# A change to a kernel

A Trainium2 kernel in raw Bass. Each change is traced through the code before it is run; then its result is given, and at the end why.

## The inputs

From the reference program:

~~~python
D_MODEL = 2048
BATCH = 1
SEQ = 512
DEPTH = 2
DEC_BATCH = 8
DEC_SEQ = 1
PAST_LEN = 4096
PAGE_SIZE = 128
HEAD_DIM = 128
H_HG = 4
H_ML = 6
H_RT = 6
W_HG = H_HG * HEAD_DIM
W_ML = H_ML * HEAD_DIM
W_RT = H_RT * HEAD_DIM
D_MIX = W_HG + W_ML + W_RT
CONV_W = 4
HG_CHUNK = 16
CHUNK = 64
ROPE_BASE = 10000.0
EPS = 1e-6
COL_SIZES = (W_HG, W_HG, W_HG,
             W_ML, W_ML, W_ML, H_ML, H_ML,
             W_RT, W_RT, W_RT,
             D_MIX)
N_IN = sum(COL_SIZES)
kernel_name = 'hymba_hgrn2_mlstm_retnet_step'
_drawn_inputs = setup_inputs
def setup_inputs(seed: int = 0) -> dict:
    key = jax.random.key(seed)
    ks = jax.random.split(key, 24)
    def nrm(k, shape, s):
        return s * jax.random.normal(k, shape, dtype=jnp.float32)
    return {
        'x_prompt': nrm(ks[0], (BATCH, SEQ, D_MODEL), 1.0),
        'x_sample': nrm(ks[1], (DEC_BATCH, DEC_SEQ, D_MODEL), 1.0),
        'state_hgrn': nrm(ks[2], (DEPTH, DEC_BATCH, H_HG, HEAD_DIM, HEAD_DIM), 0.5),
        'state_mlstm_C': nrm(ks[3], (DEPTH, DEC_BATCH, H_ML, HEAD_DIM, HEAD_DIM), 0.5),
        'state_mlstm_n': nrm(ks[4], (DEPTH, DEC_BATCH, H_ML, HEAD_DIM), 0.5),
        'state_mlstm_m': nrm(ks[5], (DEPTH, DEC_BATCH, H_ML), 1.0),
        'state_mlstm_conv': nrm(ks[6], (DEPTH, DEC_BATCH, CONV_W - 1, 2 * W_ML), 1.0),
        'state_ret': nrm(ks[7], (DEPTH, DEC_BATCH, H_RT, HEAD_DIM, HEAD_DIM), 0.5),
        'c_prompt': nrm(ks[8], (BATCH, D_MODEL), 1.0),
        'c_sample': nrm(ks[9], (DEC_BATCH, D_MODEL), 1.0),
        'g_norm': 1.0 + nrm(ks[10], (DEPTH, D_MODEL), 0.02),
        'w_ada': nrm(ks[11], (DEPTH, D_MODEL, 3 * D_MODEL), 0.5 * D_MODEL ** -0.5),
        'b_ada': nrm(ks[12], (DEPTH, 3 * D_MODEL), 0.02),
        'w_in': nrm(ks[13], (DEPTH, D_MODEL, N_IN), D_MODEL ** -0.5),
        'hgrn_lb': nrm(ks[14], (DEPTH, W_HG), 1.0),
        'mlstm_conv_w': nrm(ks[15], (DEPTH, CONV_W, 2 * W_ML), CONV_W ** -0.5),
        'mlstm_conv_b': nrm(ks[16], (DEPTH, 2 * W_ML), 0.02),
        'mlstm_b_i': nrm(ks[17], (DEPTH, H_ML), 0.1),
        'mlstm_b_f': jnp.linspace(3.0, 6.0, H_ML, dtype=jnp.float32)[None, :] + nrm(ks[18], (DEPTH, H_ML), 0.1),
        'mlstm_skip': 1.0 + nrm(ks[19], (DEPTH, W_ML), 0.02),
        'w_gn': 1.0 + nrm(ks[20], (DEPTH, D_MIX), 0.02),
        'w_out': nrm(ks[21], (DEPTH, D_MIX, D_MODEL), D_MIX ** -0.5),
        'g_final': 1.0 + nrm(ks[22], (D_MODEL,), 0.02),
    }
def setup_inputs(seed=0):
    import zlib
    import numpy as np
    out = dict(_drawn_inputs(seed))
    spreads = {}
    factors = {'mlstm_skip': 8.0, 'w_gn': 8.0, 'g_final': 2.826}
    for name, (base, spread) in spreads.items():
        noise = np.random.default_rng([zlib.crc32(name.encode()), seed]).standard_normal(out[name].shape)
        drawn = base * np.exp(spread * noise) if base else spread * noise
        out[name] = __import__('jax').numpy.asarray(drawn.astype(out[name].dtype))
    for name, factor in factors.items():
        out[name] = (out[name] * factor).astype(out[name].dtype)
    return out
~~~

## The kernel

This version passes the check below. Parts that the changes do not touch are left out, as marked.

~~~python
from contextlib import ExitStack
import numpy as np
import concourse.bass as bass
from concourse import mybir
F32 = mybir.dt.float32
F32R = mybir.dt.float32r
U8 = mybir.dt.uint8
ALU = mybir.AluOpType
ACT = mybir.ActivationFunctionType
P = 128
DEPTH, D, T, NS, HD = 2, 2048, 512, 8, 128
KB = D // P
# ... lines 13 to 18 stand in the diff
NH = H_HG + H_ML + H_RT
W_HG, W_ML, W_RT = H_HG * HD, H_ML * HD, H_RT * HD
# ... lines 21 to 25 left out
CONV_W = 4
PAD = CONV_W - 1
EPS = 1e-6
SCALE = HD ** -0.5
PAST = 4096
LEVELS = 7
ADA_N = 512
# ... lines 33 to 39 left out
FIRST_BLOCKS = ((0, 8), (8, 4), (12, 4))
# ... lines 41 to 44 left out
LOW_CUT = 4
# ... lines 46 to 58 left out
HC_D, HC_IN, HC_ST, HC_CD, HC_G = 0, 128, 640, 641, 645
# ... lines 60 to 63 left out
BASE = {"hg": 0, "ml": H_HG, "rt": H_HG + H_ML}
# ... lines 65 to 71 left out
def constants():
# ... lines 73 to 101 left out
    half = np.where(i < 64, -1.0, 1.0)[:, None]
    rp = np.concatenate([np.cos(ang), half * np.sin(ang)], 1).astype(f)
    return c, hc, rp, lm
def program(nc, x_prompt, x_sample, st_hg, st_c, st_n, st_m, st_conv, st_rt, c_prompt, c_sample, g_norm,
# ... lines 106 to 108 left out
    with ExitStack() as ctx:
        def sb(name, *shape, dt=F32):
            return ctx.enter_context(nc.sbuf_tensor(name, list(shape), dt))
        def sem(name):
            return ctx.enter_context(nc.semaphore(name))
        pj = ctx.enter_context(nc.psum_tensor("pj", [P, 4, 512], F32))
        mx = ctx.enter_context(nc.psum_tensor("mx", [P, 4, 512], F32))
        cst = sb("cst", P, N_CST)
# ... lines 117 to 124 stand in the diff
        wlo = sb("wlo", P, 2, KB * P, dt=F32R)
        xv = sb("xv", P, 2 * (PAD + TOK) + 3 * TOK)
        x0, x1 = xv[:, 0:PAD + TOK], xv[:, PAD + TOK:2 * (PAD + TOK)]
        v, q, k = (xv[:, 2 * PAD + m * TOK:2 * PAD + (m + 1) * TOK] for m in (2, 3, 4))
        t1, t2, t3, t4 = (sb(n, P, TOK) for n in ("t1", "t2", "t3", "t4"))
        with nc.sbuf_tensor("whi_third", [P, LEVELS * T], F32R) as third_t:
            pass
        whi_third = third_t[:, T * 2 + 384:T * 2 + 384 + KB * P]
# ... lines 133 to 140 left out
        with nc.sbuf_tensor("wlo_third", [P, KB * P], F32R) as wlo_third:
# ... lines 142 to 151 left out
        with nc.sbuf_tensor("spare_piece", [P, D], F32) as spare_t:
# ... lines 153 to 160 left out
        sm = sb("sm", P, 64)
# ... lines 162 to 182 left out
        gsb = sb("gsb", P, H_ML, NS)
        g8 = sb("g8", H_ML, 12, NS)
        g4 = sb("g4", H_ML, 4, NC)
        m6 = sb("m6", H_ML, NS)
# ... lines 187 to 192 stand in the diff
        ones = cst[:, C_ONE:C_ONE + 128]
# ... lines 194 to 207 left out
        hi_done, lo_done = sem("hi_done"), sem("lo_done")
        tile_done = sem("tile_done")
# ... lines 210 to 220 left out
        ada_taken, ada_sum = sem("ada_taken"), sem("ada_sum")
# ... lines 222 to 228 stand in the diff
                                         "conv", "ostr")}
# ... lines 230 to 271 left out
        def ada_slot(piece):
            s = piece % ADA_SLOTS
            first = 2 * ADA_N * s if s < 3 else (2 * (PAD + TOK) if s == 3 else 0)
            at = (levf if s < 3 else xv)[:, first:first + 2 * ADA_N]
# ... lines 276 to 283 left out
        def column_block(u):
            first, count = FIRST_BLOCKS[u // 2]
# ... lines 286 to 316 left out
        def _(e):
            def load(t, par, src):
                e.wait_ge(lo_done, t - 1)
                for b in range(2):
                    e.dma_start(raw[:, 2 * par + b, :].rearrange("p (k n) -> p k n", k=KB // 2),
                                src[:, b * KB // 2:(b + 1) * KB // 2, :]).then_inc(raw_in[par], 16)
# ... lines 323 to 340 left out
            def first_piece(p):
                at = piece_at[piece_slot[p]]
# ... lines 343 to 350 left out
                first, count = FIRST_BLOCKS[block]
                c0 = which * D + first * P
                src = w_ada[0].rearrange("(k p) n -> p k n", p=P)[:, ks * i:ks * (i + 1), c0:c0 + count * P]
# ... lines 354 to 367 left out
            for l in range(DEPTH):
# ... lines 369 to 378 left out
                def fetch(h):
# ... lines 380 to 383 left out
                    if kind == "ml":
                        if n:
                            e.wait_ge(as_["cvc"], n)
                        for j in range(2):
                            cs = slice(i * HD + j * W_ML, (i + 1) * HD + j * W_ML)
# ... lines 389 to 393 left out
                def store(h):
# ... lines 395 to 400 left out
                    if kind == "ml":
                        e.wait_ge(as_["cvo"], n + 1)
                        for j in range(2):
                            cs = slice(i * HD + j * W_ML, (i + 1) * HD + j * W_ML)
# ... lines 405 to 527 left out
                for n in range(2, KB):
# ... lines 529 to 541 left out
                    if n >= KB - 2 and l + 1 < DEPTH:
                        e.wait_ge(lo_done, (l + 1) * TILES - (KB - 1 - n))
# ... lines 544 to 560 left out
        def _(e):
            def low(t, par):
                e.wait_ge(hi_done, t + 1)
                if t == TILES + 2:
                    e.wait_ge(tile_done, t - 1)
                w = raw[:, 2 * par:2 * par + 2, :].rearrange("p a b -> p (a b)")
                for c in range(LOW_CUT):
                    cs = slice(c * KB * P // LOW_CUT, (c + 1) * KB * P // LOW_CUT)
                    last = e.tensor_tensor((wlo_third if t == 2 else wlo[:, par, :])[:, cs], w[:, cs], high_of(t)[:, cs].bitcast(F32), ALU.subtract)
                last.then_inc(lo_done, 1)
            def low_o(l, kb):
                e.wait_ge(o_hi, l * KB + kb + 1)
                e.tensor_tensor(hl[:, kb, :], o[:, kb, :], hh[:, kb, :].bitcast(F32), ALU.subtract).then_inc(o_lo, 1)
            for l in range(DEPTH):
# ... lines 575 to 584 left out
                for n in range(2, KB):
# ... lines 586 to 600 stand in the diff
            def turn(out, src, n):
                return e.matmul(out, src, cst[0:n, C_ID:C_ID + n], start=True, stop=True)
# ... lines 603 to 628 left out
            for l in range(DEPTH):
# ... lines 630 to 705 left out
                    block_columns(1)
# ... lines 707 to 712 stand in the diff
                        last = quarter(j % 2, part, parts=8)
                        if part == 7:
                            last.then_inc(tile_done, 1)
                        elif part % 2 and j == 3 and g % NH == NH - 1:
                            last.then_inc(z_quarter, 1)
                        for hook in hooks.get(part, ()):
# ... lines 719 to 753 stand in the diff
                        e.wait_ge(hs_ready, l * len(FIRST_BLOCKS) + firsts.index(kb) + 1)
                    e.wait_ge(h_ready, l * KB + kb + 1)
                    return [quarter(par, kb, parts=KB) for par in range(2)]
                tile_wait(t0, 0, l * NH)
                tile_wait(t0 + 1, 1, l * NH)
                if l == 0:
# ... lines 760 to 766 left out
                    e.wait_ge(lo_done, 3)
# ... lines 768 to 811 left out
                last[0].then_inc(tile_done, 1)
                last[1].then_inc(tile_done, 1)
                if l == 0:
                    for kb in range(10, KB):
                        last = third_block(kb)
                    last.then_inc(tile_done, 1)
# ... lines 818 to 828 left out
                    e.wait_ge(gsem["both"], l + 1)
# ... lines 830 to 845 left out
                def hooks_of(h):
                        kind, i, n, g, t = head_of(l, h)
                        ss, hc = ss2[:, g % 2], hc2[:, g % 2]
                        def sample_rows():
                            e.wait_ge(vs["qk"], g + 1)
                            e.wait_ge(as_["apart"], g + 1)
                            for j, at in enumerate((1, 2, 0)):
                                last = tr(mx[0:GR, 3, j * HD:(j + 1) * HD], apart[:, at, 0:GR], P)
# ... lines 854 to 859 stand in the diff
                            kw = kdec(LEVELS) if kind == "hg" else k
                            for c in range(NC):
                                tr(mx[:, 2, c * HD:(c + 1) * HD], kw[:, c * CH:(c + 1) * CH], P)
                        def rows():
# ... lines 864 to 873 left out
                            if h + 1 < NH and KINDS[h + 1] == "ml":
                                e.wait_ge(hist_in, 32 * (l * H_ML + h + 2 - FIRST_ML))
                                for j in range(2):
                                    last = tr(mx[:, 3, 384 + 24 * j:384 + 24 * j + 24], cvr[:, j, :], NS * PAD)
                            last.then_inc(ps["tr"], 1)
                        def scores():
                            e.wait_ge(vs["qk"], g + 1)
                            if h == 0:
                                e.wait_ge(taken, ht(g, 2))
                            if kind == "ml":
                                e.wait_ge(as_["cvo"], n + 1)
                                e.wait_ge(as_["dt"], n + 1)
                                e.wait_ge(vs["qd"], n + 1)
# ... lines 887 to 890 left out
                        def level_scores(vs_range):
                            def run():
                                for lv in vs_range:
# ... lines 894 to 899 stand in the diff
                                        e.wait_ge(vs["pred"], n * (LEVELS + 1) + (lv - 2))
                                    bank = (lv + 1) % 4
                                    for c in range(NC):
                                        for b in range(1 if lv + 1 == LEVELS else 2):
# ... lines 904 to 957 left out
                        def ml_conv():
                            e.wait_ge(taken, ht(g, 1))
# ... lines 960 to 998 left out
                def out_part(n, part):
                    if part == 0:
                        e.wait_ge(lo_done, t0 + 4 * NH + n + 1)
                        if n >= 2:
# ... lines 1003 to 1008 stand in the diff
                for n in range(2):
# ... lines 1010 to 1016 left out
                def out_pass(m):
                    if m == 0:
                        e.wait_ge(hi_done, t0 + 4 * NH + 3)
# ... lines 1020 to 1030 stand in the diff
                    for part in range(0 if n > 1 else 3, 3 if n == 2 else 4):
                        if n == 2:
# ... lines 1033 to 1051 left out
            def turned(i):
# ... lines 1053 to 1060 left out
                for c in range(4):
                    src = o[:, 4 * m + c, T:TOK] if b == 4 else o[:, 4 * m + c, b * P:(b + 1) * P]
                    last = tr(fin_bank(i)[0:n, c * P:(c + 1) * P], src, P)
                last.then_inc(fin_t, 1)
            def fin_sums(half):
                for b in ((0, 1), (2, 3, 4))[half]:
                    r = NS if b == 4 else P
                    for m, src in enumerate((zw, z)):
                        e.wait_ge(fin_acc, m * (half + 1) + 1)
                        last = e.matmul(mx[0:r, 3, b:b + 1], src[:, b * P:b * P + r], ones[:, 0:1], start=(m == 0), stop=(m == 1))
# ... lines 1071 to 1079 stand in the diff
            last_tile(0, range(KB)).then_inc(half_done, 1)
# ... lines 1081 to 1088 left out
            last_tile(1, range(9, KB)).then_inc(tile_done, 1)
# ... lines 1090 to 1095 left out
        def _(e):
            def act(out, in_, func, **kw):
                return e.activation(out, in_, func, **kw)
            e.preload_act_table_set("natural_log_exp_and_others")
            e.drain().then_inc(taken, 2)
# ... lines 1101 to 1111 left out
            act(o[:, :, T:TOK], mx[:, 3, 0:NS * KB].rearrange("p (k s) -> p k s", s=NS), ACT.Copy).then_inc(sct_taken, 1)
            for kb in range(KB):
                e.wait_ge(xt_ready, kb + 1)
                act(o[:, kb, 0:T], pj[:, kb % 4, :], ACT.Copy).then_inc(xt_taken, 1)
            def high(t, half, par, used=True):
                e.wait_ge(raw_in[par], half * 32)
                if used:
                    e.wait_ge(tile_done, t - 1)
                act(high_of(t), raw[:, 2 * par:2 * par + 2, :].rearrange("p a b -> p (a b)"), ACT.Copy).then_inc(hi_done, 1)
            def high_o(l, kb):
                act(hh[:, kb, :], o[:, kb, :], ACT.Copy).then_inc(o_hi, 1)
            def norm(n):
# ... lines 1124 to 1129 left out
                act(t3[:], t3[:], ACT.Exp, scale=-0.5).then_inc(rs_made, 1)
            def params(bank):
                act(prm[:], mx[:, bank, 0:N_PRM], ACT.Copy).then_inc(prm_taken, 1)
                act(bia[:], mx[:, bank, 128:128 + N_BIAS], ACT.Copy).then_inc(prm_taken, 1)
            def block_take(u):
# ... lines 1135 to 1138 left out
                act((qd, dt)[u % 2][:, 0:n], mx[:, 2 + u % 2, 0:n], ACT.Copy).then_inc(block_taken, 1)
            def ada_take(n, at, banks, before):
# ... lines 1141 to 1143 left out
                act(at[n % 2][:, 0:512], banks[:, n % 2, :], ACT.Copy).then_inc(ada_taken, 1)
            for l in range(DEPTH):
# ... lines 1146 to 1158 left out
                for kb in range(KB):
                    e.wait_ge(hn_ready, l * KB + kb + 1)
                    act(hh[:, kb, 0:T], (t1, t2)[kb % 2][:, 0:T], ACT.Identity, bias=mod[:, kb, 0:1]).then_inc(h_hi, 1)
# ... lines 1162 to 1183 left out
                    last.then_inc(gsem["both"], 1)
# ... lines 1185 to 1192 left out
                def gate_exps():
# ... lines 1194 to 1196 left out
                    act(g_floor[:, 0:T], g_floor[:, 0:T], ACT.Exp, scale=-1.0)
                    act(g4[:, 2, :], g4[:, 2, :], ACT.Exp)
                    act(g8[:, 0:2, :], g8[:, 4:6, :], ACT.Exp)
                    act(g8[:, 2, :], g8[:, 3, :], ACT.Exp, scale=-1.0).then_inc(gsem["a2"], 1)
# ... lines 1201 to 1217 stand in the diff
                            elif j == (0 if l else 1):
                                high(t0 + 3, (t0 + 3) // 2 + 1, 1)
                        def by_four(ap):
                            return ap.rearrange("p m (j x) -> p m j x", x=ap.shape[2] // 4)[:, :, :, 0:2]
                        def rows(scaled):
                            if g:
                                e.wait_ge(ps["tr"], g)
                            e.wait_ge(taken, ht(g, 2))
# ... lines 1226 to 1234 left out
                            act(sr[0:GR], mx[0:GR, 3, 0:3 * HD].rearrange("p (j d) -> p j d", j=3), ACT.Copy).then_inc(as_["sr"], 1)
                            if h + 1 < NH and KINDS[h + 1] == "ml":
                                act(cvc[:], mx[:, 3, 384:432].rearrange("p (j r) -> p j r", j=2), ACT.Copy).then_inc(as_["cvc"], 1)
                            act(vt[:, :, 0:HD], mx[:, 1, :].rearrange("p (c d) -> p c d", c=NC), ACT.Copy).then_inc(as_["vt"], 1)
# ... lines 1239 to 1241 left out
                            else:
                                last = act(kt, mx[:, 2, :].rearrange("p (c d) -> p c d", c=NC), ACT.Copy,
                                           scale=hc[:, HC_ST:HC_ST + 1] if scaled == "rt" else 1.0)
# ... lines 1245 to 1251 left out
                        def silu(dst, src, name, count):
                            e.wait_ge(vs[name], n + 1)
                            log1p_exp(dst, src).then_inc(as_["lg"], 1)
                            e.wait_ge(vs["ls"], count)
                            act(dst, dst, ACT.Exp).then_inc(as_["silu"], 1)
# ... lines 1257 to 1265 stand in the diff
                        elif kind == "ml":
                            take(0, x0, PAD)
                            e.wait_ge(vs["r"], n + 1)
                            act(dt[:], dt[:], ACT.Exp).then_inc(as_["dt"], 1)
                            silu(t3[:], t1[:], "conv_q", 2 * n + 1)
# ... lines 1271 to 1273 left out
                            act(cvo[:], mx[0:PAD + NS, 2, 0:2 * HD].rearrange("p (j d) -> p j d", j=2), ACT.Copy).then_inc(as_["cvo"], 1)
                            silu(t4[:], t2[:], "conv_k", 2 * n + 2)
                            take(2, v, 0)
                            rows("ml")
# ... lines 1278 to 1283 stand in the diff
                            act(t3[:], t2[:], ACT.Exp)
                            if g:
                                e.wait_ge(ps["back"], g)
                            act(k[:], t4[:], ACT.Exp, bias=lbc[:, 1, i:i + 1]).then_inc(as_["kk"], 1)
# ... lines 1288 to 1292 left out
                            take(2, v, 0)
                            rows("hg")
                        e.wait_ge(head_done, g + 1)
                        if h + 1 == NH:
                            for kb in range(12):
# ... lines 1298 to 1303 stand in the diff
                            for kb in range(12, KB - 1):
                                high_o(l, kb)
                        if kind == "ml":
                            e.wait_ge(ps["cback"], n + 1)
                            e.wait_ge(stored, 16 * stores_before(g))
                            act(ct[:], mx[:, 3, 128:256], ACT.Copy).then_inc(as_["ct"], 1)
# ... lines 1310 to 1312 left out
                        act(rstd[:], rstd[:], ACT.Exp, scale=-0.5).then_inc(as_["rs"], 1)
# ... lines 1314 to 1330 left out
            for half in range(2):
                e.wait_ge(fin_sum, half + 1)
# ... lines 1333 to 1339 left out
                for i in range(FIN_EARLY * half, len(FIN) if half else FIN_EARLY, 2):
                    b, r = FIN[i][0], fin_rows(i)
                    e.wait_ge(fin_t, i + 1)
                    act(fin_out(i), fin_bank(i)[r], ACT.Copy, scale=sm[r, b:b + 1]).then_inc(fin_act, 1)
        @block.vector
        def _(e):
            def tt(out, a_, b_, op):
                return e.tensor_tensor(out, a_, b_, op)
            def ts(out, a_, s1, s2, op0, op1=None):
                return e.tensor_scalar(out, a_, s1, s2, op0, op1) if op1 is not None else e.tensor_scalar(out, a_, s1, None, op0)
            def stt(out, a_, s, b_, op0, op1):
                return e.scalar_tensor_tensor(out=out, in0=a_, scalar=s, in1=b_, op0=op0, op1=op1)
# ... lines 1352 to 1355 left out
            def chunk_sums(out, a_, r):
                for c in range(NC):
                    cs = slice(c * CH, (c + 1) * CH)
# ... lines 1359 to 1389 left out
            for l in range(DEPTH):
                bias2 = bc(bia[:, 0:3 * KB], 2, 9)
                prm2 = bc(prm[:, R_NORM:R_NORM + KB], 2, 9)
                def add_block(u):
                    first, count, n, _pieces = column_block(u)
# ... lines 1395 to 1420 left out
                for part, (first, count) in enumerate(FIRST_BLOCKS if l == 0 else ((0, 8), (8, 8))):
# ... lines 1422 to 1449 left out
                    for kb in range(first, first + count + 1):
                        if first < kb < first + count:
                            stt((t1, t2)[kb % 2][:, 0:T], o[:, kb, 0:T], ag[:, kb, 0:1], t3[:, 0:T], M, M).then_inc(hn_ready, 1)
                        if kb > first:
                            e.wait_ge(h_hi, l * KB + kb)
                            stt(hl[:, kb - 1, 0:T], (t1, t2)[(kb - 1) % 2][:, 0:T], mod[:, kb - 1, 0:1],
                                hh[:, kb - 1, 0:T].bitcast(F32), A_, S_).then_inc(h_ready, 1)
# ... lines 1457 to 1524 left out
                def gate_sums(h):
                    if h >= FIRST_ML:
                        e.wait_ge(gate_used, l * SESSIONS[0] + min(session_of(h, 3), SESSIONS[l]))
                    for x in range(3 if h >= FIRST_ML else 0):
                        session = session_of(h, x)
                        if session < SESSIONS[l]:
                            block, src = session // 4 + l, mx[:, 3, x * P:(x + 1) * P]
# ... lines 1532 to 1536 left out
                for h in range(NH):
# ... lines 1538 to 1540 left out
                            gate_logarithms()
# ... lines 1542 to 1553 stand in the diff
                            tt(turned[:], turned[:], rope_t[:, TOK:2 * TOK], M)
                            e.drain()
                            tt(dst[:], dst[:], turned[:], A_)
                            e.drain()
                        def conv(j, dst, name):
                            src = (x0, x1)[j]
# ... lines 1560 to 1570 left out
                        if kind == "rt":
# ... lines 1572 to 1577 left out
                            tt(qd[:], q[:, 0:T], hc[:, HC_IN:HC_IN + T], M)
# ... lines 1579 to 1584 stand in the diff
                               M)
                            e.drain().then_inc(vs["a"], 1)
                        elif kind == "ml":
# ... lines 1588 to 1591 left out
                            e.drain()
# ... lines 1593 to 1598 stand in the diff
                            e.wait_ge(as_["lg"], 2 * n + 1)
# ... lines 1600 to 1605 stand in the diff
                            e.drain().then_inc(vs["qd"], 1)
                            e.wait_ge(as_["lg"], 2 * n + 2)
                            log_sigmoid(t4[:], t2[:], "ls")
# ... lines 1609 to 1614 stand in the diff
                            e.drain().then_inc(vs["a"], 1)
                        else:
                            chunk_decay, token_decay = sm[:, 16:16 + NC], t3[:, T:TOK]
# ... lines 1618 to 1624 left out
                                e.tensor_copy(new[:, :, 1, :], old[:, :, 1, :])
# ... lines 1626 to 1631 stand in the diff
                            e.drain()
                            tt(t4[:], t2[:], f, S_)
                            e.drain().then_inc(vs["d1"], 1)
                            e.wait_ge(as_["kk"], n + 1)
                            ts(t3[:], t3[:], lbv[:, 1, i:i + 1], lbv[:, 0, i:i + 1], M, A_)
                            e.drain()
                            for m in range(1, LEVELS + 1):
# ... lines 1639 to 1641 left out
                                e.drain()
# ... lines 1643 to 1653 stand in the diff
                                for x in (-1, 0) if lv == 0 else (lv,):
                                    bank = mx[:, (x + 1) % 4, 0:256].rearrange("p (c t) -> p c t", c=NC)
                                    for b in range(1 if x + 1 == LEVELS else 2):
                                        r = slice(64 * b, 64 * b + 64)
# ... lines 1658 to 1689 left out
                        if h + 1 == NH:
                            for kb in range(LOW_FIRST):
                                e.wait_ge(o_hi, l * KB + kb + 1)
                                tt(hl[:, kb, :], o[:, kb, :], hh[:, kb, :].bitcast(F32), S_).then_inc(o_lo_first, 1)
# ... lines 1694 to 1696 left out
                        for c in range(NC):
# ... lines 1698 to 1700 left out
                            else:
                                stt(st[:, c, 0:w], st[:, c - 1, 0:w], chunk_decay[:, c:c + 1], uc, M, A_)
                            e.drain()
                        e.drain().then_inc(vs["chain"], 1)
# ... lines 1705 to 1710 stand in the diff
                            tt(big.rearrange("p (j n) -> p j n", j=4), ss4, mx[:, 0:4, 256:512], M)
# ... lines 1712 to 1775 left out
                        dst = o[:, BASE[kind] + i, :]
# ... lines 1777 to 1795 left out
                for n in range(KB if l == 0 else KB - 1):
                    if n < 2:
                        e.wait_ge(y_first[n], (l + 1) * 16)
                    else:
# ... lines 1800 to 1810 stand in the diff
                    if l < DEPTH - 1:
# ... lines 1812 to 1819 left out
            gt, yt = mod[:, 2 * KB + n, :], y_tile(n)
            gain = bia[:, 3 * KB + n:3 * KB + n + 1]
            def scaled_copies(first, last):
                for i in range(first, last, 2):
                    b, r = FIN[i][0], fin_rows(i)
                    e.wait_ge(fin_t, i + 1)
# ... lines 1826 to 1841 stand in the diff
                tt(z[:, cs], o[:, n, cs], o[:, n, cs], M)
                e.drain().then_inc(fin_acc, 1)
                ts(o[:, n, cs], o[:, n, cs], gain, None, M)
# ... lines 1845 to 1873 left out
~~~

## The check

Each version is built for the chip and then run in the instruction-level simulator with its race detector on. The run must end, and the outputs must be finite and agree with the reference within bounds. A version can fail by a data race, a semaphore race, a deadlock, NaN or inf, wrong values, a read of memory that it has not written, or a refusal by the build. The simulator fills memory that was never written with NaN and refuses most reads of bytes that still belong to an earlier tile.

## Change 1, to the kernel above

~~~diff
--- before.py
+++ after.py
@@ -13,6 +13,8 @@
 TOK = T + NS
 HALF = TOK // 2
 QUART = TOK // 4
+SPLIT = (0, 240, TOK)
+LAST_SPLIT = (0, 256, TOK)
 CH = 128
 NC = T // CH
 H_HG, H_ML, H_RT = 4, 6, 6
@@ -117,8 +119,8 @@
         lmask = sb("lmask", P, LEVELS * 128, dt=U8)
         with nc.sbuf_tensor("rows", [P, 2 * KB * TOK], F32) as rows_t:
             pass
-        hh = sb("hh", P, KB, TOK, dt=F32R)
-        hl = sb("hl", P, KB, TOK, dt=F32R)
+        h2 = sb("h2", P, 2, KB, TOK, dt=F32R)
+        hh, hl = h2[:, 0], h2[:, 1]
         o = sb("o", P, KB, TOK)
         raw = sb("raw", P, RAW, KB * P // 2)
         whi = sb("whi", P, 2, KB * P, dt=F32R)
@@ -187,6 +189,12 @@
         hos = sw
         y_kept = nc.dram_tensor("y_kept", [DEPTH, P, KB * TOK], F32, kind="Internal").ap()
         rows_kept = nc.dram_tensor("rows_kept", [DEPTH, 2 * H_ML, T], F32, kind="Internal").ap()
+        def tokens(b, split=SPLIT):
+            return slice(split[b], split[b + 1])
+        def width(b, split=SPLIT):
+            return slice(0, split[b + 1] - split[b])
+        def crossed(bank, split=SPLIT):
+            return bank[:, split[1]:2 * split[1]]
         def y_tile(n):
             return (x0, x1)[n][:, 0:TOK] if n < 2 else (t1, t2, t3, t4)[n % 4][:]
         ident = cst[:, C_ID:C_ID + 128]
@@ -222,7 +230,7 @@
         rs_made = sem("rs_made")
         sq_acc, sq_sum = sem("sq_acc"), sem("sq_sum")
         h_hi, hn_ready, h_ready, hs_ready = sem("h_hi"), sem("hn_ready"), sem("h_ready"), sem("hs_ready")
-        taken = sem("taken")
+        taken, left_copied, left_taken = sem("taken"), sem("left_copied"), sem("left_taken")
         out_added = sem("out_added")
         head_done = sem("head_done")
         ps = {n: sem("p_" + n) for n in ("score", "tr", "u", "o", "back", "cback",
@@ -586,15 +594,39 @@
                     low(l * TILES + 4 * NH + n, n % 2)
         @block.tensor
         def _(e):
+            def left_high(bank, w, kb, start, stop, split=SPLIT):
+                return e.matmul(bank[:, 0:2 * split[1]].rearrange("p (m t) -> p m t", m=2), w, h2[:, :, kb, tokens(0, split)],
+                                start=start, stop=stop)
+            def right_high(bank, w, kb, start, stop, split=SPLIT):
+                cs = tokens(1, split)
+                out = bank[:, width(1, split)]
+                e.matmul(out, w, hh[:, kb, cs], start=start, stop=False)
+                return e.matmul(out, w, hl[:, kb, cs], start=False, stop=stop)
+            def low_part(bank, w, kb, b, start, stop, split=SPLIT):
+                out = bank[:, width(1, split)] if b else crossed(bank, split)
+                return e.matmul(out, w, hh[:, kb, tokens(b, split)], start=start, stop=stop)
+            def block_product(banks, wh, wl, kb):
+                cs = slice(kb * P, (kb + 1) * P)
+                first, final = kb == 0, kb == KB - 1
+                left_high(banks[0], wh[:, cs], kb, first, False)
+                right_high(banks[1], wh[:, cs], kb, first, False)
+                low_part(banks[0], wl[:, cs], kb, 0, False, final)
+                return low_part(banks[1], wl[:, cs], kb, 1, False, final)
+            def high_products(banks, wh, kb):
+                cs = slice(kb * P, (kb + 1) * P)
+                left_high(banks[0], wh[:, cs], kb, kb == 0, False)
+                return right_high(banks[1], wh[:, cs], kb, kb == 0, False)
+            def low_products(banks, wl, kb):
+                cs = slice(kb * P, (kb + 1) * P)
+                low_part(banks[0], wl[:, cs], kb, 0, False, kb == KB - 1)
+                return low_part(banks[1], wl[:, cs], kb, 1, False, kb == KB - 1)
+            def tile_banks(par):
+                return pj[:, 2 * par], pj[:, 2 * par + 1]
             def quarter(par, part, ready=None, parts=4):
                 for kb in range(KB // parts * part, KB // parts * (part + 1)):
                     if ready is not None:
                         ready(kb)
-                    for b in range(2):
-                        for m, (w, x) in enumerate(((whi, hh), (wlo, hh), (whi, hl))):
-                            last = e.matmul(pj[:, 2 * par + b, 0:HALF], w[:, par, kb * P:(kb + 1) * P],
-                                            x[:, kb, b * HALF:(b + 1) * HALF],
-                                            start=(kb == 0 and m == 0), stop=(kb == KB - 1 and m == 2))
+                    last = block_product(tile_banks(par), whi[:, par], wlo[:, par], kb)
                 return last
             def tr(out, src, n):
                 return e.transpose(out, src, cst[0:n, C_ID:C_ID + n])
@@ -707,6 +739,8 @@
                 def tile_wait(t, j, g):
                     e.wait_ge(lo_done, t + 1)
                     e.wait_ge(taken, g * 4 + (j + 1))
+                    if g * 4 + j > 1:
+                        e.wait_ge(left_taken, g * 4 + j - 1)
                 def tile(t, j, g, hooks):
                     tile_wait(t + j, j, g)
                     for part in range(8):
@@ -719,35 +753,27 @@
                             hook()
                 def third(t, g):
                     e.wait_ge(hi_done, t + 1)
-                    for m, (w, x) in enumerate(((whi_third, hh), (whi_third, hl), (wlo[:, 0, :], hh))):
-                        if m == 2:
-                            e.wait_ge(lo_done, t + 1)
-                        for kb in range(KB):
-                            for b in range(2):
-                                last = e.matmul(mx[:, b, 0:HALF], w[:, kb * P:(kb + 1) * P], x[:, kb, b * HALF:(b + 1) * HALF],
-                                                start=(kb == 0 and m == 0), stop=(kb == KB - 1 and m == 2))
+                    for kb in range(KB):
+                        high_products((mx[:, 0], mx[:, 1]), whi_third, kb)
+                    e.wait_ge(lo_done, t + 1)
+                    for kb in range(KB):
+                        last = low_products((mx[:, 0], mx[:, 1]), wlo[:, 0], kb)
                     last.then_inc(tile_done, 1)
                 def third_block(kb):
-                    for b in range(2):
-                        for m, (w, x) in enumerate(((whi_third, hh), (wlo_third, hh), (whi_third, hl))):
-                            last = e.matmul(mx[:, b, 0:HALF], w[:, kb * P:(kb + 1) * P], x[:, kb, b * HALF:(b + 1) * HALF],
-                                            start=(kb == 0 and m == 0), stop=(kb == KB - 1 and m == 2))
-                    return last
+                    return block_product((mx[:, 0], mx[:, 1]), whi_third, wlo_third, kb)
                 def by_pass(t, par, hooks):
                     e.wait_ge(hi_done, t + 1)
                     e.wait_ge(taken, 3)
-                    for m, (w, x) in enumerate(((whi, hh), (whi, hl), (wlo, hh))):
-                        if m == 2:
-                            e.wait_ge(lo_done, t + 1)
-                        for kb in range(KB):
-                            for b in range(2):
-                                last = e.matmul(pj[:, 2 * par + b, 0:HALF], w[:, par, kb * P:(kb + 1) * P],
-                                                x[:, kb, b * HALF:(b + 1) * HALF],
-                                                start=(kb == 0 and m == 0), stop=(kb == KB - 1 and m == 2))
-                            if (m, kb) == (2, KB - 1):
-                                last.then_inc(tile_done, 1)
-                            for hook in hooks.get((m, kb), ()):
-                                hook()
+                    e.wait_ge(left_taken, 1)
+                    for kb in range(KB):
+                        high_products(tile_banks(par), whi[:, par], kb)
+                    e.wait_ge(lo_done, t + 1)
+                    for kb in range(KB):
+                        last = low_products(tile_banks(par), wlo[:, par], kb)
+                        if kb == KB - 1:
+                            last.then_inc(tile_done, 1)
+                        for hook in hooks.get((2, kb), ()):
+                            hook()
                 def pair_block(kb):
                     firsts = [first for first, _ in FIRST_BLOCKS] if l == 0 else [0, 8]
                     if kb in firsts:
@@ -854,6 +880,7 @@
                             return last
                         def v_rows():
                             e.wait_ge(taken, ht(g, 2))
+                            e.wait_ge(left_taken, 4 * g + 3)
                             for c in range(NC):
                                 tr(mx[:, 1, c * HD:(c + 1) * HD], v[:, c * CH:(c + 1) * CH], P)
                         def k_rows():
@@ -894,6 +921,7 @@
                                     if lv < 0:
                                         e.wait_ge(as_["kk"], n + 1)
                                         e.wait_ge(taken, ht(g, 1))
+                                        e.wait_ge(left_taken, 4 * g + 2)
                                     else:
                                         e.wait_ge(vs["lev"], n * LEVELS + (lv + 1))
                                     if lv >= 3:
@@ -1003,6 +1031,7 @@
                             e.wait_ge(out_added, l * KB + n - 1)
                         else:
                             e.wait_ge(taken, (l + 1) * NH * 4 + n + 1)
+                            e.wait_ge(left_taken, (l + 1) * NH * 4 + n - 1)
                     last = quarter(n % 2, part, (lambda kb: o_ready(e, l, kb)) if n == 0 else None)
                     if part == 3:
                         last.then_inc(tile_done, 1)
@@ -1020,11 +1049,11 @@
                         e.wait_ge(out_added, l * KB + 1)
                     if m == 2:
                         e.wait_ge(lo_done, t0 + 4 * NH + 3)
-                    w, x = ((whi, hh), (whi, hl), (wlo, hh))[m]
-                    for kb in range(KB):
-                        for b in range(2):
-                            last = e.matmul(pj[:, b, 0:HALF], w[:, 0, kb * P:(kb + 1) * P], x[:, kb, b * HALF:(b + 1) * HALF],
-                                            start=(kb == 0 and m == 0), stop=(kb == KB - 1 and m == 2))
+                    for kb in range(KB // 2 * m if m < 2 else 0, KB // 2 * (m + 1) if m < 2 else KB):
+                        if m < 2:
+                            high_products(tile_banks(0), whi[:, 0], kb)
+                        else:
+                            last = low_products(tile_banks(0), wlo[:, 0], kb)
                     if m == 2:
                         last.then_inc(tile_done, 1)
                 for n in range(KB if l == 0 else KB - 1):
@@ -1071,9 +1100,9 @@
                 last.then_inc(fin_sum, 1)
             def last_tile(b, kbs):
                 for kb in kbs:
-                    for m, (w, x) in enumerate(((whi, hh), (whi, hl), (wlo, hh))):
-                        last = e.matmul(pj[:, 2 + b, 0:HALF], w[:, 1, kb * P:(kb + 1) * P], x[:, kb, b * HALF:(b + 1) * HALF],
-                                        start=(kb == 0 and m == 0), stop=(kb == KB - 1 and m == 2))
+                    cs = slice(kb * P, (kb + 1) * P)
+                    (right_high if b else left_high)(pj[:, 2 + b], whi[:, 1, cs], kb, kb == 0, False, LAST_SPLIT)
+                    last = low_part(pj[:, 2 + b], wlo[:, 1, cs], kb, b, False, kb == KB - 1, LAST_SPLIT)
                 return last
             e.wait_ge(lo_done, DEPTH * TILES)
             e.wait_ge(out_added, DEPTH * KB - 2)
@@ -1201,17 +1230,20 @@
                 def head(h):
                         kind, i, n, g, t0 = head_of(l, h)
                         hc = hc2[:, g % 2]
-                        def take(j, dst, off, scale=1.0, swapped=None):
+                        def take(j, dst, off, scale=1.0, swapped=None, nth=None):
                             t = t0 + j
-                            src = (mx[:, 0], mx[:, 1]) if (h, j) == (0, 2) else (pj[:, 2 * (j % 2)], pj[:, 2 * (j % 2) + 1])
+                            banks = (mx[:, 0], mx[:, 1]) if (h, j) == (0, 2) else (pj[:, 2 * (j % 2)], pj[:, 2 * (j % 2) + 1])
+                            left, cs = tokens(0), tokens(1)
+                            right = banks[1][:, width(1)]
                             e.wait_ge(tile_done, t + 1)
-                            for b in range(2):
-                                cs = slice(b * HALF, (b + 1) * HALF)
-                                last = act(dst[:, off + b * HALF:off + (b + 1) * HALF], src[b][:, 0:HALF],
-                                           ACT.Copy, scale=scale)
-                                if swapped is not None:
-                                    act(swapped[0:64, cs], src[b][64:128, 0:HALF], ACT.Copy, scale=scale)
-                                    last = act(swapped[64:128, cs], src[b][0:64, 0:HALF], ACT.Copy, scale=scale)
+                            act(dst[:, off:off + left.stop], banks[0][:, left], ACT.Copy, scale=scale).then_inc(left_copied, 1)
+                            last = act(dst[:, off + cs.start:off + cs.stop], right, ACT.Copy, scale=scale)
+                            if swapped is not None:
+                                act(swapped[0:64, cs], right[64:128], ACT.Copy, scale=scale)
+                                act(swapped[64:128, cs], right[0:64], ACT.Copy, scale=scale)
+                                e.wait_ge(left_taken, 4 * g + (j if nth is None else nth) + 1)
+                                act(swapped[0:64, left], dst[64:128, off:off + left.stop], ACT.Copy)
+                                last = act(swapped[64:128, left], dst[0:64, off:off + left.stop], ACT.Copy)
                             last.then_inc(taken, 1)
                             if h or j > 1:
                                 high(t + 2, (t + 2) // 2 + 1, j % 2)
@@ -1257,9 +1289,9 @@
                         if kind == "rt":
                             if g:
                                 take(0, x0, PAD, swapped=t3)
-                            take(1, x1, PAD, SCALE, swapped=t4)
+                            take(1, x1, PAD, SCALE, swapped=t4, nth=1 if g else 0)
                             if g == 0:
-                                take(0, x0, PAD, swapped=t3)
+                                take(0, x0, PAD, swapped=t3, nth=1)
                             take(2, v, 0)
                             e.wait_ge(hc_in[g % 2], 16 * same_parity(g))
                             rows("rt")
@@ -1278,6 +1310,7 @@
                         else:
                             take(0, x0, PAD)
                             f = x0[:, PAD:PAD + TOK]
+                            e.wait_ge(left_taken, 4 * g + 1)
                             e.drain()
                             log1p_exp(t1[:], f).then_inc(as_["l1"], 1)
                             e.wait_ge(vs["d1"], n + 1)
@@ -1298,6 +1331,7 @@
                                 e.wait_ge(z_quarter, 3 * l + kb // 4 + 1)
                                 high_o(l, kb)
                         take(3, z, 0)
+                        e.wait_ge(left_taken, 4 * g + 4)
                         e.drain()
                         log1p_exp(zw[:], z[:]).then_inc(as_["lgz"], 1)
                         if h + 1 == NH:
@@ -1542,12 +1576,19 @@
                         kind, i, n, g, _t = head_of(l, h)
                         ss, hc, nr = ss2[:, g % 2], hc2[:, g % 2], nr2[:, g % 2]
                         gain = prm[:, R_GN + BASE[kind] + i:R_GN + BASE[kind] + i + 1]
+                        def left(j, dst, off, scale=1.0, nth=None):
+                            bank = mx[:, 0] if (h, j) == (0, 2) else pj[:, 2 * (j % 2)]
+                            at = dst[:, off:off + SPLIT[1]]
+                            e.wait_ge(left_copied, 4 * g + (j if nth is None else nth) + 1)
+                            stt(at, crossed(bank), scale, at, M, A_).then_inc(left_taken, 1)
+                            e.drain()
                         def log_sigmoid(dst, src, name):
                             stt(dst, src, 0.0, dst, MIN, S_)
                             e.drain().then_inc(vs[name], 1)
                         def blocks(src, dst):
                             tt(dst.rearrange("p (s d) -> p s d", s=2), bc(src, 1, 2), bc(pair, 2, HD), M)
                         def rope(j, dst, nth):
+                            left(j, (x0, x1)[j], PAD, (1.0, SCALE)[j], nth)
                             e.wait_ge(taken, ht(g, nth))
                             turned = (t3, t4)[j]
                             tt(dst[:], (x0, x1)[j][:, PAD:PAD + TOK], rope_t[:, 0:TOK], M)
@@ -1579,6 +1620,7 @@
                             if g:
                                 rope(1, k, 1)
                             e.drain().then_inc(vs["qk"], 1)
+                            left(2, v, 0)
                             gate_sums(h)
                             e.wait_ge(ps["score"], scorec(l, h, 1))
                             tt(a, mx[:, 0, :].rearrange("p (c t) -> p c t", c=NC), bc(hc[:, HC_D:HC_D + CH], 1, NC),
@@ -1593,6 +1635,7 @@
                             tt(dt[:].rearrange("p (c t) -> p c t", c=NC), dt[:].rearrange("p (c t) -> p c t", c=NC),
                                bc(cst[:, C_NEG:C_NEG + 128], 1, NC), A_)
                             e.drain().then_inc(vs["r"], 1)
+                            left(0, x0, PAD)
                             e.wait_ge(taken, ht(g, 0))
                             e.wait_ge(as_["cvc"], n + 1)
                             conv(0, t1, "conv_q")
@@ -1600,6 +1643,7 @@
                             log_sigmoid(t3[:], t1[:], "ls")
                             e.wait_ge(as_["silu"], 2 * n + 1)
                             tt(q[:], t1[:], t3[:], M)
+                            left(1, x1, PAD)
                             e.wait_ge(taken, ht(g, 1))
                             conv(1, t2, "conv_k")
                             tt(qd[:], q[:, 0:T], iw, M)
@@ -1609,6 +1653,7 @@
                             e.wait_ge(as_["silu"], 2 * n + 2)
                             stt(k[:], t2[:], SCALE, t4[:], M, M)
                             e.drain().then_inc(vs["qk"], 1)
+                            left(2, v, 0)
                             gate_sums(h)
                             e.wait_ge(ps["score"], scorec(l, h, 1))
                             tt(t1[:, 0:T], mx[:, 0, :], dt[:], M)
@@ -1626,6 +1671,7 @@
                             def q_step(m):
                                 w = paired(qd[:], m)
                                 tt(w[:, :, 1, :], w[:, :, 1, :], folded(m, 0), M)
+                            left(0, x0, PAD)
                             e.wait_ge(as_["l1"], n + 1)
                             f = x0[:, PAD:PAD + TOK]
                             stt(t2[:], f, 0.0, t1[:], MIN, S_)
@@ -1643,11 +1689,14 @@
                             e.memset(a[64:128, :, 0:64], 0.0)
                             if h == FIRST_ML - 1:
                                 gate_copies()
+                            left(1, x1, PAD, SCALE)
                             e.wait_ge(taken, ht(g, 1))
                             tt(qd[:], x1[:, PAD:PAD + T], t3[:, 0:T], M)
                             e.drain().then_inc(vs["lev"], 1)
                             e.sem_inc(vs["qk"], 1)
                             for lv in range(LEVELS):
+                                if lv + 1 == LEVELS:
+                                    left(2, v, 0)
                                 e.wait_ge(ps["score"], scorec(l, h, lv + 2))
                                 q_step(lv + 1)
                                 e.drain().then_inc(vs["lev"] if lv + 1 < LEVELS else vs["kw"], 1)
@@ -1705,6 +1754,7 @@
                         ss4 = ss.rearrange("p (j s) v -> p j (s v)", s=2)
                         tt(ss4, ss4, mx[:, 0:4, 256:512], A_)
                         e.drain().then_inc(vs["ss"], 1)
+                        left(3, z, 0)
                         e.wait_ge(ps["o"], g + 1)
                         if kind == "ml":
                             den, den2 = sm[:, 34:38], sm[:, 20:24]
@@ -1800,11 +1850,13 @@
                         e.wait_ge(y_in[n % 4], (l * (KB // 4 - (n % 4 < 2)) + (n + 2) // 4) * 16)
                     e.wait_ge(tile_done, l * TILES + 4 * NH + n + 1)
                     gt, yt = mod[:, 2 * KB + n, :], y_tile(n)
-                    p0, p1 = pj[:, 2 * (n % 2), 0:HALF], pj[:, 2 * (n % 2) + 1, 0:HALF]
-                    stt(o[:, n, 0:HALF], p0, gt[:, 0:1], yt[:, 0:HALF], M, A_)
-                    stt(o[:, n, HALF:T], p1[:, 0:T - HALF], gt[:, 0:1], yt[:, HALF:T], M, A_)
-                    tt(sm[:, 0:NS], p1[:, T - HALF:HALF], gt[:, 1:9], M)
-                    e.drain()
+                    p0, p1 = pj[:, 2 * (n % 2), width(0)], pj[:, 2 * (n % 2) + 1, width(1)]
+                    cut = SPLIT[1]
+                    stt(o[:, n, 0:cut], p0, gt[:, 0:1], yt[:, 0:cut], M, A_)
+                    stt(o[:, n, cut:T], p1[:, 0:T - cut], gt[:, 0:1], yt[:, cut:T], M, A_)
+                    tt(sm[:, 0:NS], p1[:, T - cut:TOK - cut], gt[:, 1:9], M)
+                    e.drain()
+                    stt(o[:, n, 0:cut], crossed(pj[:, 2 * (n % 2)]), gt[:, 0:1], o[:, n, 0:cut], M, A_)
                     tt(o[:, n, T:TOK], yt[:, T:TOK], sm[:, 0:NS], A_)
                     e.drain().then_inc(out_added, 1)
                     square(n, n < KB - 1)
@@ -1826,16 +1878,18 @@
                     ts(fin_out(i), fin_bank(i)[r], sm[r, b:b + 1], None, M).then_inc(fin_dve, 1)
             e.wait_ge(y_in[n % 4], ((DEPTH - 1) * (KB // 4) + KB // 4) * 16)
             for half in range(2):
-                cs = slice(half * HALF, TOK if half else HALF)
+                cs, cut = tokens(half, LAST_SPLIT), LAST_SPLIT[1]
                 if half == 0:
                     e.wait_ge(half_done, 1)
-                    stt(o[:, n, cs], pj[:, 2, 0:HALF], gt[:, 0:1], yt[:, cs], M, A_)
+                    stt(o[:, n, cs], pj[:, 2, width(0, LAST_SPLIT)], gt[:, 0:1], yt[:, cs], M, A_)
+                    e.drain()
+                    stt(o[:, n, cs], crossed(pj[:, 2], LAST_SPLIT), gt[:, 0:1], o[:, n, cs], M, A_)
                     e.drain()
                 else:
                     e.wait_ge(tile_done, DEPTH * TILES)
-                    p1 = pj[:, 3, 0:HALF]
-                    stt(o[:, n, HALF:T], p1[:, 0:T - HALF], gt[:, 0:1], yt[:, HALF:T], M, A_)
-                    tt(sm[:, 8:8 + NS], p1[:, T - HALF:HALF], gt[:, 1:9], M)
+                    p1 = pj[:, 3, width(1, LAST_SPLIT)]
+                    stt(o[:, n, cut:T], p1[:, 0:T - cut], gt[:, 0:1], yt[:, cut:T], M, A_)
+                    tt(sm[:, 8:8 + NS], p1[:, T - cut:TOK - cut], gt[:, 1:9], M)
                     e.drain()
                     tt(o[:, n, T:TOK], yt[:, T:TOK], sm[:, 8:8 + NS], A_)
                     e.drain().then_inc(out_added, 1)
~~~

### Trace

1. The diff, hunk by hunk.
 - New `SPLIT = (0, 240, 520)` and `LAST_SPLIT = (0, 256, 520)`.
 - `hh`, `hl` become the two halves of `h2`, with the same total bytes.
 - Helpers `tokens`, `width`, `crossed`; new semaphores `left_copied`, `left_taken`.
 - PE helpers: one matmul multiplies whi by the left tokens of hh and hl into columns 0:480 of the left bank. The low weight times hh goes to columns 240:480, and the right tokens go to the other bank.
 - `tile_wait`, `by_pass`, `v_rows`, the level −1 scores and `out_part` gain `left_taken` waits.
 - `third`, `third_block`, `out_pass` and `last_tile` use the helpers.
 - ACT `take` copies the left part, increments `left_copied`, then copies the right. Swapped left halves come from SBUF after `left_taken`.
 - Vector `left` adds the crossed part, at four places per head.
 - The output adds and the final tile also add the crossed columns.

2. Shapes. `left_high` streams `h2[:, :, kb, 0:240]`, which is [128, 2, 240], so 480 columns fit one 512-word bank. With `LAST_SPLIT` it is 2*256 = 512, exactly one bank. The right side is 280 or 264 columns. h2's later dimensions step inside a partition, so the operand is legal. Legality closes.

3. Accumulation. Is the low product added to the right words? At kb = 0 `left_high` starts the bank and sets the bits of 0:480; `low_part(..., 0, False, ...)` then adds to 240:480. By the Trainium skill's PSUM page, a matmul without the first flag adds where the bit is set. Columns 0:240 hold whi·hh, and 240:480 hold whi·hl + wlo·hh. The right bank starts at its own hh matmul and receives all three products. The sum is complete.

4. Values. `take` writes `scale*left`, and `left` computes `crossed*scale + at`. For rt, j=1 has `SCALE` on both sides; j=0 uses 1.0. Output: `p1[:, T - cut:TOK - cut]` is 272:280, the eight samples. The last half uses 256:264 of its 264. A drain stands before each crossed add to `o`. Each `scalar_tensor_tensor` has one PSUM tensor input and one in SBUF. These values close.

5. Counts. `taken` begins at 2, `left_taken` at 0. `tile_wait` for tile 4g+j asks `left_taken >= 4g+j-1`, which is the take two tiles earlier. At g=1, j=0 this is 3, covering tiles 0 to 2. At g=15, j=3 it is 62, covering j=1. `out_part` n=0, l=0 asks 63 (j=2 of the last head), and n=1 asks 64. `by_pass` asks 1; the first take of g=0 is j=1, so the parity-1 pair is free. The counts agree.

6. Reversed order at g=0. Does it deadlock? ACT does take(1, nth=0): `left_copied` becomes 1, then it waits `left_taken >= 1`. Vector's `rope` passes its `nth` to `left`, so the entry with nth=0 waits for 1 and increments. Then take(0, nth=1) waits for 2, which the second rope supplies. `rope` calls `left` before its wait on `taken`, so no cycle forms there.

7. Readers of merged data. hg's f is read by ACT after `left_taken >= 4g+1`; z after 4g+4; v by PE after 4g+3; raw x1 by PE after 4g+2. Conv on Vector follows `left` with its drain. rt's swapped left halves follow `left_taken`. Each printed reader is covered.

8. Does `left(3, z, 0)`, placed before `e.wait_ge(ps["o"], g + 1)`, block take 3? ACT's `head_done >= g + 1` already stands ahead of take(3), whose z the same head's gate needs, so that wait cannot mean the end of head g. Hook positions inside tile 3 are left out; no printed line shows a cycle.

9. Bank reuse in `mx`. For `(h, j) == (0, 2)` the tile lies in `mx[:, 0]` and `mx[:, 1]`. Before the change ACT read both, and `taken` released both. Now the last read of `mx[:, 0]` is Vector's `stt(at, crossed(bank), ...)`, columns 240:480, released only by `left_taken` reaching 4g+3. Who writes `mx[:, 0]` next? `scores`, whose result Vector reads as `tt(a, mx[:, 0, :]...)`. Its waits:
 `e.wait_ge(vs["qk"], g + 1)` and `if h == 0: e.wait_ge(taken, ht(g, 2))`.
 No `left_taken` wait was added there.

10. Could `vs["qk"]` cover that read? In the rt branch the order is `e.drain().then_inc(vs["qk"], 1)`, then `left(2, v, 0)`, then the score wait. The increment precedes the read, so it does not. Could `taken`? ACT increments it after its right copy. Vector begins its crossed read at `left_copied`, so the two run side by side. ACT's finish does not imply Vector's; if Vector is late with rope, `taken` may already be there when `qk` fires. Then PE begins score matmuls in `mx[:, 0]` as Vector starts reading the same bank on the same partitions.

11. Could an earlier PE wait close it? `v_rows` waits `left_taken >= 4g + 3`; if it always ran before `scores`, the queue would order them. The hook table is left out. The printed waits point the other way: `scores` repeats the `taken` wait for h == 0 that `v_rows` already makes, and the `qk` wait that `sample_rows` also makes. For h > 0 `scores` has no wait on tile 2 at all, which suits a place ahead of the v transposes. So the ordering is not shown, and the special wait suggests `scores` depends on it itself.

12. `v_rows` itself writes `mx[:, 1]`, which only ACT reads, and it has both waits. The level −1 bank 0 scores of hg are not at h == 0, as the g == 0 branch sits in rt. These places close.

13. `out_pass` now reads hl in its first pass. Tile n=0 already passed `o_ready` for every kb, and the final tile comes later still. `third` and `by_pass` follow the pair blocks. No early read is found.

14. Weighing. Arithmetic, shapes and counts hold. The fault met first is the released bank: `scores` at h == 0 is ordered against ACT's read of `mx[:, 0]`, but not against Vector's new one. The forecast is a data race in PSUM in the first head, with the doubt that hidden hook order may put `v_rows` first.

Verdict before the run: it fails with a data race (chance of passing: 42 in 100).

### Result

The version failed with a data race.

~~~text
PsumBankConflict: PSUM bank conflict (core 0): PE WRITE(mx) and the earlier DVE READ(mx) both use PSUM bank 4, partitions 0-31, and nothing orders them: the earlier instruction is DVE instruction #111 and engine PE is only synchronized with DVE instructions through #110.
Prior Instruction I-22639 : DVE TensorScalarPtr wait:S[left_copied]>=3 out=[dt.float32@xv_set+1046:[[2606, 128], [1, 240]]] in=[dt.float32@mx_set+240:[[2048, 128], [1, 240]], 1, dt.float32@xv_set+1046:[[2606, 128], [1, 240]]] op0=AluOpType.mult reverse0=False op1=AluOpType.add reverse1=False apply_transpose=False is_tensor_scalar_addr=False is_scalar_tensor_tensor=True is_tensor_tensor_scan=False negate_second_output=False  update:S[left_taken]++1
Current Instruction I-3196 :  PE Matmult wait:S[taken]>=5 out=[dt.float32@mx_set:[[2048, 128], [1, 128]]] in=[dt.float32@xv_set+1566:[[2606, 128], [1, 128]], dt.float32@xv_set+2086:[[2606, 128], [1, 128]]] start_tensor_calc=True stop_tensor_calc=True tile_size=(128, 128) tile_position=(0, 0) 
~~~

## Trying a fix

Steps 9 to 11 found this fault: DVE #111 is `left(2, v, 0)`, reading `mx` columns 240:480 after `left_copied` reaches 3, and PE's score matmul waits only for `taken` at 5. The repair needs `left_taken` at 4g+3 in `scores`; the other printed bank releases have their counts.

~~~diff
--- before.py
+++ after.py
@@ -908,4 +908,5 @@
                             if h == 0:
                                 e.wait_ge(taken, ht(g, 2))
+                                e.wait_ge(left_taken, 4 * g + 3)
                             if kind == "ml":
                                 e.wait_ge(as_["cvo"], n + 1)
~~~

`left_taken` reaches 4g+3 only when Vector has finished its crossed read, so the first score matmul follows it. At h == 0 that read stands after the `qk` increment and before Vector's score wait, so the new wait closes no cycle. The count fits both layers, g = 0 and g = 16. The remaining doubt is the part of the run never reached: left-out hooks around tile 3 may wait on something behind `left(3, z, 0)`. A pass is the likelier end. Chance of passing: 77 in 100.

The patched version passed the check.

The pass confirms that the added wait closes the reported race, and that neither the left-out hooks nor `left(3, z, 0)` closes a cycle in the simulator; the patched version was not run on a chip. The patch cures the fault: the wait is met by the increment on Vector's own read. It gives up only the overlap of that read with the first scores at h == 0.

## Why change 1 failed

The deciding rule is from the Trainium skill's PSUM page: two engines may not use one bank and quadrant at once, even at disjoint columns. Before the change ACT alone read tile 2 in that bank, so `taken` sufficed. On a chip an overlap would raise the collision error and mostly corrupt Vector's read; this was not run there.

The trace in hindsight. Steps 9 and 10 decided it, and both hold.

One false step: step 12, "`mx[:, 1]`, which only ACT reads". Vector also reads that bank, in `tt(ss4, ss4, mx[:, 0:4, 256:512], A_)`. Tile 2's right part there does have ACT as its sole reader, so the step's conclusion holds.

Step 11 was a guess over the hidden hook table; the result settles it, since no earlier PE wait covered the read. Steps 8 and 13 also lean on left-out lines. The patched version, which adds only one wait, settles their doubts for the simulator. The trace named no second fault, and none showed.

To carry over. When a second engine starts reading a PSUM bank that one engine used to drain, check that every access of that bank and quadrant by another engine, reads included, is ordered against the new read. For a later access, a semaphore that it already waits on gives that order only if its count cannot be reached before the new read has finished.
